# A change to a kernel

A Trainium2 kernel in raw Bass. Each change is traced through the code before it is run; then its result is given, and at the end why.

## The inputs

From the reference program:

~~~python
D_MODEL = 1024
BATCH = 1
SEQ = 256
DEPTH = 2
HEAD_DIM = 64
EPS = 1e-6
SWA_Q_HEADS = 8
SWA_KV_HEADS = 2
SWA_GROUP = SWA_Q_HEADS // SWA_KV_HEADS
WINDOW = 128
BLOCK = 128
SWA_WIDTH = SWA_Q_HEADS * HEAD_DIM
KV_WIDTH = SWA_KV_HEADS * HEAD_DIM
SSM_WIDTH = D_MODEL // 2
SSM_GROUP_CH = 16
SSM_GROUPS = SSM_WIDTH // SSM_GROUP_CH
SSM_STATE = 64
DT_MIN = 0.001
DT_MAX = 0.1
EVEN_IN = SWA_WIDTH + 2 * KV_WIDTH + SSM_WIDTH
EVEN_MIX = SWA_WIDTH + SSM_WIDTH
SB_HEADS = D_MODEL // HEAD_DIM
SB_WIDTH = SB_HEADS * HEAD_DIM
SB_BLOCK = 128
D_FF = -(-8 * D_MODEL // (3 * 256)) * 256
N_EVEN = (DEPTH + 1) // 2
N_ODD = DEPTH // 2
DEPTH_2 = 1
GLA_HEADS = 4
GLA_DK = 64
GLA_DV = 128
GLA_LOWRANK = 16
GLA_TAU = 16.0
GLA_CHUNK = 64
MOBA_HEADS = 8
MOBA_DH = 64
MOBA_BLOCK = 256
MOBA_TOPK = 3
MOBA_QCHUNK = 128
REL_BUCKETS = 32
REL_MAX_DIST = 128
MEM_LEN = 256
MEM_HEADS = 4
MEM_DH = 128
N_GROUPS = 4
EXPERTS_PER_GROUP = 8
N_EXPERTS = N_GROUPS * EXPERTS_PER_GROUP
def setup_inputs(seed=0):
    out = dict(first_inputs(seed))
    for name, value in second_inputs(seed + 1).items():
        if name != "x":
            out[name + "_2"] = value
    return out
def setup_inputs(seed=0):
    import zlib
    import numpy as np
    out = dict(_drawn_inputs(seed))
    spreads = {}
    factors = {'even_norm': 3.682,
     'q_norm': 5.761,
     'k_norm': 8.0,
     'sinks': 4.31,
     'ssm_a_re': 56.502,
     'ssm_c_im': 2.692,
     'ssm_b_glu': 8.0,
     'odd_norm': 2.729,
     'g_mem_2': 8.0,
     'g_mix_2': 3.109,
     'b_alpha_2': 3.601,
     'g_gla_head_2': 3.69,
     'g_cross_2': 8.0,
     'b_router_group_2': 28.896,
     'b_router_expert_2': 57.288,
     'g_final_2': 8.057,
     'g_moe_2': 8.0,
     'w_router_group_2': 2.77,
     'w_router_expert_2': 2.835}
    for name, (base, spread) in spreads.items():
        noise = np.random.default_rng([zlib.crc32(name.encode()), seed]).standard_normal(out[name].shape)
        drawn = base * np.exp(spread * noise) if base else spread * noise
        out[name] = __import__('jax').numpy.asarray(drawn.astype(out[name].dtype))
    for name, factor in factors.items():
        out[name] = (out[name] * factor).astype(out[name].dtype)
    return out
~~~

## The kernel

This version passes the check below. Parts that the changes do not touch are left out, as marked.

~~~python
from contextlib import ExitStack
import math
import numpy as np
import concourse.bass as bass
from concourse import mybir
F32 = mybir.dt.float32
F32R = mybir.dt.float32r
I32 = mybir.dt.int32
U32 = mybir.dt.uint32
ALU = mybir.AluOpType
ACT = mybir.ActivationFunctionType
AX = mybir.AxisListType
P = 128
T = 256
D = 1024
# ... lines 16 to 32 left out
RING = 6
# ... lines 34 to 44 left out
EXPERT_SLAB = (7, 2, 3, 6, 4, 5, 8, 9, 10, 11, 0, 1)
STREAM = [("u", 2), ("kv", 1), ("q", 2), ("glu", 1), ("even_out_a", 2), ("even_out_b", 2), ("ffn0", 3 * FFN_UNITS),
          ("odd_q0", 2), ("odd_k0", 2), ("odd_v0", 2), ("odd_q1", 2), ("odd_k1", 2), ("odd_v1", 2),
          ("odd_out", 4), ("ffn1", 3 * FFN_UNITS),
          ("g_q", 1), ("g_k", 1), ("g_v", 2), ("g_r", 2), ("m_q", 2), ("m_k", 2), ("m_v", 2),
          ("z", 8), ("proj_g", 2), ("proj_m", 2), ("mix_out", 4),
# ... lines 51 to 56 left out
SPLIT_NAMES = (["ffn0"] + [f"odd_{c}{half}" for half in range(2) for c in "qkv"]
               + ["ffn1", "g_q", "g_k", "g_v", "g_r", "m_q", "m_k", "m_v", "z", "mem_k", "c_q", "mem_v"])
# ... lines 59 to 63 left out
VA = ["v", "a"]
ATTENTION = [("_s", ["v"] * 8), ("_pt", VA * 4), ("_o", ["v", "a"])]
def attention_tiles(name):
    return [(name + part, who) for part, who in ATTENTION]
TILE_PLAN = ([("cols", ["v"]), ("norm0", VA * 2), ("u", ["a"] * 2), ("ssm_c", ["v"] * 2), ("ssm_w", ["a"] * 8),
              ("kv", ["a"]), ("q", ["a"]), ("ssm_k", ["a"]), ("q", ["a"]), ("swa_qT", ["a"] * 2), ("swa_kT", ["v"]),
              ("swa_s", ["v"] * 8)]
             + [("glu", ["a"] * 2), ("swa_pt", VA * 4), ("swa_o", VA), ("norm1", ["v"] * 4), ("norm2", ["v"] * 4), ("odd_q0", ["v"] * 2), ("odd_k0", ["v"] * 2), ("sb0_s", ["v"] * 8), ("odd_v0", VA),
# ... lines 72 to 82 stand in the diff
TILE_NO, TILE_WHO, TILE_COUNT = {}, [], {}
for _name, _who in TILE_PLAN:
    for _w in _who:
# ... lines 86 to 89 left out
ROW_NORM = {0: 0, 1: 8, 2: 16, 3: 24, 4: 32, 6: 40, 7: 48, 5: 56}
ROW_LOADS, MISC_LOADS = 17, 9
RESIDUAL_NO = {"even_out": 0, "ffn0": 1, "odd_out": 2, "ffn1": 3, "mix_out": 4, "c_out": 5, "moe": 6}
# ... lines 93 to 100 stand in the diff
    exact = REL_BUCKETS // 2
    nf = np.maximum(n, 1).astype(np.float32)
    large = exact + (np.log(nf / exact) / math.log(REL_MAX_DIST / exact) * (REL_BUCKETS - exact)).astype(np.int32)
# ... lines 104 to 107 left out
        self.engine, self.sem, self.count = engine, sem, 0
    def mark(self, instruction):
        self.count += 1
        instruction.then_inc(self.sem, 1)
        return self.count
    def done(self, instruction):
        self.engine.wait_ge(self.sem, self.mark(instruction))
def build(nc, a, out):
    with ExitStack() as ctx:
# ... lines 117 to 122 left out
        def sem(name):
            return ctx.enter_context(nc.semaphore(name))
        ring_byte = next_byte()
        ring = sb("ring", [P, SLABS, PIECE])
        X = sb("X", [P, 2, D])
        XN = sb("XN", [P, 2, D])
        HT_byte = next_byte()
        HT = sb("HT", [P, KT, T])
        MT = sb("MT", [P, KT, T])
        ident = sb("ident", [P, P])
# ... lines 133 to 141 left out
        router_b = sb("router_b", [P, 36])
# ... lines 143 to 148 left out
        ms = sb("ms", [P, 36])
# ... lines 150 to 154 left out
        def at(first, *shape):
            n = int(np.prod(shape))
            assert first + n <= ARENA
            v = arena[:, first:first + n]
            if len(shape) == 2:
                return v.rearrange("p (a b) -> p a b", a=shape[0])
            if len(shape) == 3:
                return v.rearrange("p (a b c) -> p a b c", a=shape[0], b=shape[1])
            return v
# ... lines 164 to 180 left out
        yT = XN[:, 0, :].rearrange("p (a b) -> p a b", a=4)
        G = [XN[:, i, :].rearrange("p (t c) -> p t c", c=CHUNKS) for i in range(2)]
# ... lines 183 to 195 left out
        oq, ok, ov = at(0, 8, T), at(2048, 8, T), at(4096, 2, D)
        S1, A1, R1 = at(6144, 8, 384), at(9216, 8, 384), at(12288, 8, 384)
        g_q, g_k, g_v, g_r = at(0, 2, T), at(512, 2, T), at(1024, 2, 512), at(2048, 2, 512)
        m_q, m_k, m_v = at(3072, 4, T), at(4096, 4, T), at(5120, 2, 512)
        g_la, g_b, g_d1, g_d2 = at(6144, 2, T), at(6656, 2, T), at(7168, 2, T), at(7680, 2, T)
        g_x = [at(8192 + 512 * i, 2, T) for i in range(4)]
        g_kl, g_att, g_st, g_o = at(10240, 2, T), at(10752, 2, 4, P), at(11776, 2, 3, P), at(12544, 2, 4, P)
        g_gain = at(13568, 512)
        alrT = at(14080, T)
        S2, PT2 = at(6144, 8, 384), at(9216, 8, 384)
        g_osq = at(14336, 2, 4, P)
        sig = [at(c, 2, T) for c in (15360, 15872, 0, 512, 1024, 1536, 2048, 2560)]
        ptmp = at(10240, 2, 512)
# ... lines 209 to 215 stand in the diff
        HT_hi, HT_lo = sb_over("HT_hi", [P, KT, T], ring_byte, PIECE * RING), sb_over("HT_lo", [P, KT, T], HT_byte, 0)
        HTm_hi, HTm_lo = sb_over("HTm_hi", [P, KT, T], arena_byte, 9216), sb_over("HTm_lo", [P, KT, T], arena_byte, 7168)
        HB_hi, HB_lo = (sb_over("HB_hi", [P, 2, 512], arena_byte, 15360),
                        sb_over("HB_lo", [P, 2, 512], arena_byte, 10240))
        mGT, mS, mSW, mSWT = at(0, KT, P), at(1024, 2, P), at(1280, 2, P), at(1536, T)
        mHT, mY = at(1792, 4, P), at(2816, D)
        mE, mG, mH = at(3840, 2 * UNIT), at(5200, 2 * UNIT), at(5712, 2 * UNIT)
        mRK, mAS = at(4608, 2, N_EXPERTS), at(4672, 2, N_EXPERTS)
        earlier, ones, slot_no = at(4736, P), at(4864, P), at(4992, TEAM, SLOTS)
        need = at(5120, 16)
        rounds_i = need[:, 15:16].bitcast(I32)
        gfin = at(13312, D)
        rt = at(6480, 256)
        spare = [at(11264, PIECE), at(14336, PIECE), at(7168, PIECE), at(9216, PIECE),
                 MT[:, :, :].rearrange("p a b -> p (a b)"), HT[:, :, :].rearrange("p a b -> p (a b)")]
        BT = XN[:, :, :].rearrange("p a (h k) -> p (a h) k", k=T)
# ... lines 232 to 241 left out
        bias_stored, bias_loaded = sem("bias_stored"), sem("bias_loaded")
# ... lines 243 to 245 left out
        bank_full = sem("bank_full")
        emptied = {"v": sem("vector_emptied"), "a": sem("scalar_emptied")}
        mean_sq, normed = sem("mean_square_ready"), sem("normed_ready")
# ... lines 249 to 266 left out
        swa_qn = sem("swa_qk_normed")
        scored, expd, probs = sem("scores_ready"), sem("exp_ready"), sem("probs_ready")
# ... lines 269 to 274 stand in the diff
        gla_st, gla_out = sem("gla_states_ready"), sem("gla_out_ready")
        merged = sem("merged_ready")
# ... lines 277 to 290 left out
        def full_count(name, i):
            return TILE_NO[(name, i)] + 1
# ... lines 293 to 297 left out
        def open_tile(pe, name, i):
            n = TILE_NO[(name, i)]
            if n >= 4:
                pe.wait_ge(emptied[TILE_WHO[n - 4]], TILE_WHO[:n - 3].count(TILE_WHO[n - 4]))
            return bank(name, i)
        def full_tile(eng, name, i):
            eng.wait_ge(bank_full, full_count(name, i))
            return bank(name, i)
        def wait_emptied(eng, name, i):
            who, n = emptied_count(name, i)
            eng.wait_ge(emptied[who], n)
# ... lines 309 to 333 left out
        def _(sp):
            def load(k, src, t=0, it=None):
# ... lines 336 to 339 left out
                dst = ring[:, k % RING, :].rearrange("p (k c) -> p k c", k=n)
                sp.dma_start(dst, src).then_inc(loaded[k % RING], 16)
# ... lines 342 to 372 left out
            def moe():
# ... lines 374 to 376 left out
                def put(g, k, src):
# ... lines 378 to 380 left out
                    if team0 and SLABS <= k < SLABS + EXTRA:
                        n = k - SLABS
                        if n < 2:
                            sp.wait_ge(normed, 12)
# ... lines 385 to 388 left out
                        else:
                            sp.wait_ge(bank_full, full_count("router", 0))
# ... lines 391 to 402 left out
                    dst = ring[:, EXPERT_SLAB[slot], :].rearrange("p (k c) -> p k c", k=src.shape[1])
                    sp.dma_start(dst, src).then_inc(expert_loaded[slot], 16)
# ... lines 405 to 425 left out
            for tb in range(2):
                sp.dma_start(X[:, tb, :], a["x"][0, tb * P:(tb + 1) * P, :]).then_inc(x_loaded[tb], 16)
# ... lines 428 to 440 left out
            sp.dma_start(router_b[:, 0:4], a["b_router_group_2"][0].partition_broadcast(P)).then_inc(misc_loaded, 16)
            sp.dma_start(router_b[:, 4:36], a["b_router_expert_2"][0].partition_broadcast(P)).then_inc(misc_loaded, 16)
# ... lines 443 to 468 left out
            for tb in range(2):
                sp.wait_ge(fin, tb + 1)
                sp.dma_start(out[0, tb * P:(tb + 1) * P, :], XN[:, tb, :]).then_inc(out_stored, 16)
            sp.wait_ge(out_stored, 32)
        @block.gpsimd
        def _(pool):
# ... lines 475 to 534 left out
            pool.wait_ge(bank_full, full_count("ssm_c", 1))
            o.done(pool.tensor_copy(decay, ssm[:, 9, :].unsqueeze(2).to_broadcast([P, STATE_TILES, CHUNKS])))
# ... lines 537 to 539 left out
            for t, x, y in zip(wtmp, (1, 0), (0, 1)):
# ... lines 541 to 548 left out
            for b, lo, hi in bucket_ranges():
                pool.tensor_copy(bias_row[:, T - 1 - hi:T - lo], relT[:, b:b + 1].to_broadcast([8, hi - lo + 1]))
            o.done(pool.memset(bias_row[:, 383:384], NEG))
            pool.dma_start(bias_dram, bias_row[:, :].unsqueeze(1).to_broadcast([8, P, 384])).then_inc(bias_stored, 16)
            hd = qkv[:, :, 0:640].rearrange("p b (h d) -> p b h d", d=64)
            pool.wait_ge(swa_r, 1)
            for tb in range(2):
                r = sm[:, 140 + 10 * tb:150 + 10 * tb].unsqueeze(2).to_broadcast([P, 10, 64])
# ... lines 557 to 560 left out
                    o.mark(pool.tensor_copy(kdup[:, tb, :, 64 * half:64 * half + 64],
                                                  qkv[:, tb, 512:640].rearrange("p (k d) -> p k d", k=2)))
            pool.wait_ge(g_order, o.count)
# ... lines 564 to 570 stand in the diff
                .then_inc(gain_loaded, 16)
            pool.wait_ge(bank_full, full_count("g_oT", 1))
            pool.dma_start(mem_raw, a["mem_2"][0].rearrange("(b p) d -> p b d", p=P)).then_inc(mem_loaded, 16)
            pool.wait_ge(normed, 16)
# ... lines 575 to 582 left out
        def _(act):
# ... lines 584 to 590 left out
            def norm_sq(n, src):
                for tb in range(2):
# ... lines 593 to 598 left out
                    act.activation(XN[:, tb, :], src[:, tb, :], ACT.Square, scale=1.0 / 32,
                                   accum_out=ms[:, 2 * n + tb:2 * n + tb + 1]).then_inc(mean_sq, 1)
            def norm_columns(n, dst=HT):
                for i in (1, 3):
                    b = full_tile(act, f"norm{n}", i)
                    for kk in range(2):
                        kt = 2 * i + kk
                        ins = act.activation(dst[:, kt, :], b[:, kk * T:(kk + 1) * T], ACT.Copy,
                                             scale=cols[:, ROW_NORM[n] + kt:ROW_NORM[n] + kt + 1])
                    ins.then_inc(emptied["a"], 1)
            def empty(name, i, dst, rearr=None, scale=1.0, n=512):
                b = full_tile(act, name, i)[:, 0:n]
                if rearr:
                    b = b.rearrange("p (a b) -> p a b", a=rearr)
                act.activation(dst, b, ACT.Copy, scale=scale).then_inc(emptied["a"], 1)
            def softmax_exp(name, S, heads, spans, scale=1.0):
                act.wait_ge(scored, ATT[name] + 1)
                for k, (c0, c1) in enumerate(spans):
                    for h in range(heads):
                        i = k * heads + h
                        ins = act.activation(S[:, h, c0:c1], S[:, h, c0:c1], ACT.Exp, bias=sm[:, 16 + i:17 + i],
                                             scale=scale, accum_out=sm[:, 32 + i:33 + i])
# ... lines 621 to 624 left out
            def norm_columns_split(n, hi=HT_hi):
                for i in range(4):
                    b = full_tile(act, f"norm{n}", i)
                    for kk in range(2):
                        kt = 2 * i + kk
                        ins = act.activation(hi[:, kt, :], b[:, kk * T:(kk + 1) * T], ACT.Copy,
                                             scale=cols[:, ROW_NORM[n] + kt:ROW_NORM[n] + kt + 1])
                    ins.then_inc(ht_hi, 1)
            def piece_hi_part(name, n, it=None):
                k = FIRST_PIECE[name] + n
                h = SPLIT_NO[k]
                turn = 16 * (k // RING + 1)
                act.wait_ge(loaded[k % RING], turn if it is None else it * (16 * LOOP_PIECES // RING) + turn)
                if h >= HI_SLABS:
                    used = SPLIT_PIECES[h - HI_SLABS] + 1
                    act.wait_ge(piece_used, used if it is None else it * LOOP_PIECES + used)
                act.activation(piece_hi[:, h % HI_SLABS, :], ring[:, k % RING, :], ACT.Copy).then_inc(hi_made, 1)
            def glu(layer):
                base = layer * FFN_UNITS
                def unit(u, pieces, it=None):
                    act.wait_ge(gate_scaled, base + u + 1 if it is None else it * 4 + (base + u + 1))
                    act.activation(GE[:, u % 2, :], GH[:, u % 2, :], ACT.Exp, scale=-1.0).then_inc(gate_exp, 1)
# ... lines 647 to 656 left out
            act.activation(dt_rows.rearrange("j (g n) -> j g n", g=2), log_dt.unsqueeze(2).to_broadcast([16, 2, STATES]),
                           ACT.Exp).then_inc(s_dt, 1)
            act.wait_ge(s_th, 1)
            act.activation(ssm[:, 9, :], ssm[:, 3, :], ACT.Exp, scale=float(CHUNK))
            act.activation(ssm[:, 4, :], ssm[:, 3, :], ACT.Exp).then_inc(s_decay, 1)
# ... lines 662 to 671 left out
            def input_weights(tiles):
                for i in tiles:
                    part, g = i // 2 % 2, 2 * (i // 4) + i % 2
                    b = full_tile(act, "ssm_w", i).rearrange("p (a b) -> p a b", a=4)
                    act.activation(W1T[:, part, 4 * g:4 * g + 4, :], b, ACT.Copy).then_inc(emptied["a"], 1)
            act.wait_ge(s_ph, 1)
            act.activation(Es, Es, ACT.Sin, scale=-2 * 3.1415925)
            act.activation(Ec, Ec, ACT.Sin, scale=-2 * 3.1415925, bias=half_pi).then_inc(s_tab, 1)
# ... lines 680 to 715 left out
            act.nop().then_inc(emptied["a"], 1)
# ... lines 717 to 731 left out
            for half in range(2):
                act.wait_ge(s_gel, half + 1)
                act.activation(MT[:, 4 + 2 * half:6 + 2 * half, :], MT[:, 2 * half:2 * half + 2, :], ACT.Exp,
                               scale=-1.0).then_inc(s_gele, 1)
# ... lines 736 to 739 left out
            for i in range(2):
# ... lines 741 to 744 left out
                ins.then_inc(emptied["a"], 1)
# ... lines 746 to 758 left out
            piece_hi_part("odd_v0", 0)
            piece_hi_part("odd_v0", 1)
            piece_hi_part("odd_q1", 0)
            piece_hi_part("odd_q1", 1)
            for half in range(2):
# ... lines 764 to 766 left out
                o.done(act.activation(A1, A1, ACT.Exp, scale=-1.0))
                act.activation(A1, A1, ACT.Ln, bias=one[:, 0:1]).then_inc(expd, 1)
                if half == 0:
                    piece_hi_part("odd_k1", 0)
                b = full_tile(act, f"odd_v{half}", 1)
                act.wait_ge(normed, 6)
                for tb in range(2):
                    ins = act.activation(ov[:, tb, 512 * half + 256:512 * half + 512], b[:, tb * 256:tb * 256 + 256],
                                         ACT.Copy, scale=ms[:, 22 + tb:23 + tb])
                ins.then_inc(emptied["a"], 1)
                if half == 0:
                    piece_hi_part("odd_k1", 1)
                    piece_hi_part("odd_v1", 0)
                act.wait_ge(probs, ATT[name] + 1)
                act.activation(S1, S1, ACT.Exp).then_inc(expd, 1)
                if half == 0:
                    piece_hi_part("odd_v1", 1)
                pt_odd(name, A1, 384)
                empty(name + "_o", 1, MT[:, 4 * half + 2:4 * half + 4, :], 2)
            for n in range(4):
                piece_hi_part("ffn1", n)
            norm_columns_split(3)
            norm_sq(3, X)
            glu(1)
# ... lines 791 to 815 stand in the diff
            o.done(act.activation(g_d1, g_d1, ACT.Exp, scale=-1.0))
            act.activation(g_d2, g_d1, ACT.Ln, bias=one[:, 0:1]).then_inc(gla_l, 1)
            act.wait_ge(gla_d, 1)
            act.activation(g_x[0], g_d1, ACT.Exp, scale=1.0 / GLA_TAU)
            act.activation(g_x[1], g_d1, ACT.Exp, scale=-1.0 / GLA_TAU)
            act.activation(g_x[2], g_d2, ACT.Exp, scale=1.0 / GLA_TAU)
            act.activation(ssm[:, 21, 0:8], g_b.rearrange("p a (n c) -> p (a n) c", c=GLA_CHUNK)[:, :, GLA_CHUNK - 1],
                           ACT.Exp, scale=1.0 / GLA_TAU)
# ... lines 824 to 832 stand in the diff
            for odd in range(2):
                b = full_tile(act, "g_o", odd).rearrange("p (b h v) -> p b h v", b=2, h=2)
                for tb in range(2):
                    ins = act.activation(g_o[:, tb, odd::2, :], b[:, tb], ACT.Copy)
                ins.then_inc(emptied["a"], 1)
# ... lines 838 to 840 left out
            empty("moba_o", 1, MT[:, 6:8, :], 2)
            empty("g_oT", 1, MT[:, 2:4, :], 2)
            gates((6, 7))
            norm_sq(5, mem_raw)
            for name in ("mem_k", "c_q"):
                for i in range(2):
                    piece_hi_part(name, i)
            norm_columns_split(5, HTm_hi)
            norm_sq(6, X)
            empty("mem_k", 1, c_k[:, 2:4, :], 2)
            norm_columns_split(6)
            for i in range(2):
                piece_hi_part("mem_v", i)
            empty("c_q", 1, c_q[:, 2:4, :], 2)
            softmax_exp("c", S3, 4, ((0, T), (T, 2 * T)), scale=float(P) ** -0.5).then_inc(expd, 1)
# ... lines 856 to 863 stand in the diff
                act.activation(q[:, 60:64], q[:, 0:4], ACT.Exp, bias=q[:, 64:65], accum_out=q[:, 65:66])
                act.activation(q[:, 66:67], q[:, 67:68], ACT.Exp).then_inc(rt_exp, 1)
            def gathered(g):
                act.wait_ge(m_gathered, g + 1)
                for kt in range(4):
                    ins = act.activation(mGT[:, kt, :], ps[:, 0, kt * P:(kt + 1) * P], ACT.Copy,
                                         scale=moe_gain[:, kt:kt + 1])
                ins.then_inc(m_gt["a"], 1)
            def turned(g):
                act.wait_ge(m_turned, g + 1)
                act.activation(mSWT, ps[:, 6, 0:T], ACT.Copy).then_inc(m_swt, 1)
# ... lines 875 to 877 left out
            def team(g, it, look):
                act.wait_ge(m_gate, g + 1)
                act.activation(mE, ps[:, 2, :], ACT.Exp, scale=-1.0).then_inc(m_exp, 1)
                act.wait_ge(m_h_turned, g + 1)
                act.activation(mHT, ps[:, 7, :].rearrange("p (a b) -> p a b", a=4), ACT.Copy).then_inc(m_ht, 1)
                act.wait_ge(m_y_full, g + 1)
                act.activation(mY[:, 0:512], ps[:, 4, :], ACT.Copy).then_inc(m_y["a"], 1)
# ... lines 885 to 889 left out
            norm_sq(8, X)
        @block.tensor
        def _(pe):
# ... lines 893 to 896 left out
            def norm(n, wait=True):
                banks = [open_tile(pe, f"norm{n}", i) for i in range(4)]
                fillers = FILLERS.get(n, (0, 0))
# ... lines 900 to 912 stand in the diff
                    pe.transpose(ps[:, 4, 0:P], ident[:, :], ident[:, :])
                if wait:
                    wait_all_emptied(pe, f"norm{n}")
            def spread_roots(n):
                pe.wait_ge(root_rows, RAW_NORMS.index(n) + 1)
                for tb in range(2):
                    ins = pe.matmul(ps[:, 4, tb * P:(tb + 1) * P], roots[n][0][:, tb, :], ident[:, :], start=True, stop=True)
                ins.then_inc(root_full, 1)
            def feature_major(name, count, src=HT, kts=8, first=0):
                per = 2048 // kts // P
                for i in range(first, first + count):
                    w = piece(FIRST_PIECE[name] + i, kts)
                    for half in range(per // 2):
# ... lines 926 to 933 left out
                        ins.then_inc(bank_full, 1)
                pe.wait_ge(bank_full, full_count(name, (first + count) * (per // 2) - 1))
                pe.nop().then_inc(piece_used, 1)
            def token_major(name, count, src=HT, first=0):
                for i in range(first, first + count):
# ... lines 939 to 946 left out
                    ins.then_inc(bank_full, 1)
                pe.wait_ge(bank_full, full_count(name, first + count - 1))
# ... lines 949 to 979 left out
            def feature_major_split(name, count, hi=HT_hi, lo=HT_lo, first=0, after=None):
                for i in range(first, first + count):
# ... lines 982 to 992 left out
                    ins.then_inc(bank_full, 1)
                pe.wait_ge(bank_full, full_count(name, first + count - 1))
                pe.nop().then_inc(piece_used, 1)
            def token_major_split(name, count, hi=HT_hi, lo=HT_lo):
                for i in range(count):
# ... lines 998 to 1006 left out
                    ins.then_inc(bank_full, 1)
                pe.wait_ge(bank_full, full_count(name, count - 1))
# ... lines 1009 to 1051 left out
            def scores(name, q, k, heads=range(8)):
                for h in heads:
                    b = open_tile(pe, name + "_s", h)
                    pe.matmul(b[:, 0:T], q(h)[:, P:T], k(h)[:, 0:T], start=True, stop=True)
                    pe.matmul(b[:, T:384], q(h)[:, 0:P], k(h)[:, 0:P], start=True, stop=True).then_inc(bank_full, 1)
            def turn_probs(name, S, ready, heads=range(8)):
                pe.wait_ge(ready[0], ready[1])
                for h in heads:
# ... lines 1060 to 1062 left out
                    ins.then_inc(bank_full, 1)
            def weighted_values(name, PT, v):
                for t in range(2):
# ... lines 1066 to 1073 left out
                    ins.then_inc(bank_full, 1)
# ... lines 1075 to 1079 left out
            pe.transpose(bank("cols", 0)[:, P:P + 16], dt_rows, ident[0:16, 0:16]).then_inc(bank_full, 1)
# ... lines 1081 to 1083 left out
            for i in range(2):
# ... lines 1085 to 1087 left out
                ins.then_inc(bank_full, 1)
            for i in range(8):
# ... lines 1090 to 1095 left out
                ins.then_inc(bank_full, 1)
# ... lines 1097 to 1120 left out
            ins.then_inc(bank_full, 1)
# ... lines 1122 to 1133 left out
            for i in range(2):
# ... lines 1135 to 1139 left out
                ins.then_inc(bank_full, 1)
# ... lines 1141 to 1144 left out
            ins.then_inc(bank_full, 1)
# ... lines 1146 to 1162 left out
            spread_roots(2)
# ... lines 1164 to 1180 left out
            output_done("odd_out")
            norm(3, wait=False)
# ... lines 1183 to 1188 stand in the diff
            b = open_tile(pe, "g_alr", 0)
            for part in (HT_hi, HT_lo):
# ... lines 1191 to 1193 left out
            ins.then_inc(bank_full, 1)
            wait_emptied(pe, "g_alr", 0)
            b = open_tile(pe, "g_a", 0)
            for hp in range(2):
                ins = pe.matmul(b[:, hp * T:(hp + 1) * T], alpha_w[:, hp * P:(hp + 1) * P], alrT[0:16, :],
                                start=True, stop=True)
            ins.then_inc(bank_full, 1)
            feature_major_split("m_q", 2)
            feature_major_split("m_k", 2)
            token_major_split("m_v", 2)
# ... lines 1204 to 1206 left out
            for tb in range(2):
                for hp in range(2):
                    ins = pe.transpose(b[:, tb * T + hp * P:tb * T + (hp + 1) * P], g_x[2][:, hp, tb * P:(tb + 1) * P],
                                       ident[:, :])
            ins.then_inc(bank_full, 1)
            for odd in range(2):
# ... lines 1213 to 1219 left out
                ins.then_inc(bank_full, 1)
            wait_emptied(pe, "g_kT", 0)
            for t, chunks in enumerate(((0, 2), (1,))):
# ... lines 1223 to 1232 left out
                ins.then_inc(bank_full, 1)
            pe.wait_ge(gla_st, 1)
            wait_all_emptied(pe, "g_att")
            for odd in range(2):
# ... lines 1237 to 1248 left out
                ins.then_inc(bank_full, 1)
# ... lines 1250 to 1255 left out
            for i in range(2):
                b = open_tile(pe, "g_oT", i)
# ... lines 1258 to 1261 left out
                ins.then_inc(bank_full, 1)
            wait_all_emptied(pe, "g_oT")
# ... lines 1264 to 1287 left out
            for h in range(MEM_HEADS):
# ... lines 1289 to 1292 left out
                ins.then_inc(bank_full, 1)
            token_major_split("mem_v", 2, HTm_hi, HTm_lo)
            pe.wait_ge(probs, 5)
            for h in range(MEM_HEADS):
# ... lines 1297 to 1301 left out
                ins.then_inc(bank_full, 1)
            wait_all_emptied(pe, "mem_v")
            for t in range(2):
# ... lines 1305 to 1311 left out
                ins.then_inc(bank_full, 1)
# ... lines 1313 to 1320 left out
            ins.then_inc(bank_full, 1)
# ... lines 1322 to 1330 left out
            pe.matmul(b[:, 64:96], ones, mAS[:, 1, :], start=False, stop=True).then_inc(bank_full, 1)
# ... lines 1332 to 1430 left out
        def _(ve):
# ... lines 1432 to 1440 left out
            def norm(n, src):
                y = ms[:, 18 + 2 * n:20 + 2 * n]
                ve.wait_ge(mean_sq, 2 * n + 2)
                rsqrt(ms[:, 2 * n:2 * n + 2], y)
                if n in RAW_NORMS:
                    ve.nop().then_inc(normed, 2)
                    ve.tensor_copy(roots[n][0], y.unsqueeze(2).to_broadcast([P, 2, P])).then_inc(root_rows, 1)
                    return
                for tb in range(2):
                    ve.tensor_scalar(XN[:, tb, :], src[:, tb, :], y[:, tb:tb + 1], None, ALU.mult).then_inc(normed, 1)
            def keep_roots(n):
                ve.wait_ge(root_full, RAW_NORMS.index(n) + 1)
                o.done(ve.tensor_copy(roots[n][1], ps[:, 4, 0:T]))
            def norm_columns(n, dst=HT):
                for i in (0, 2):
                    b = full_tile(ve, f"norm{n}", i)
                    for kk in range(2):
                        kt = 2 * i + kk
                        ins = ve.tensor_scalar(dst[:, kt, :], b[:, kk * T:(kk + 1) * T],
                                               cols[:, ROW_NORM[n] + kt:ROW_NORM[n] + kt + 1], None, ALU.mult)
                    ins.then_inc(emptied["v"], 1)
            def empty(name, i, dst, rearr=None, scale=None, n=512):
                b = full_tile(ve, name, i)[:, 0:n]
                if rearr:
                    b = b.rearrange("p (a b) -> p a b", a=rearr)
                if scale is None:
                    ve.tensor_copy(dst, b).then_inc(emptied["v"], 1)
                else:
                    ve.tensor_scalar(dst, b, scale, None, ALU.mult).then_inc(emptied["v"], 1)
# ... lines 1470 to 1481 left out
            def masked_scores(name, S, mask, heads=range(8)):
                for h in heads:
# ... lines 1484 to 1487 left out
                    ins.then_inc(emptied["v"], 1)
                ve.wait_ge(emptied["v"], emptied_count(name + "_s", heads[-1])[1])
# ... lines 1490 to 1514 left out
            def norm_columns_split(n, hi=HT_hi, lo=HT_lo):
                for i in range(4):
                    b = full_tile(ve, f"norm{n}", i)
                    col = lambda kt: cols[:, ROW_NORM[n] + kt:ROW_NORM[n] + kt + 1]
                    ve.wait_ge(ht_hi, 4 * SPLIT_NORMS.index(n) + i + 1)
                    for kk in range(2):
                        kt = 2 * i + kk
                        ins = ve.scalar_tensor_tensor(lo[:, kt, :], b[:, kk * T:(kk + 1) * T], col(kt),
                                                      hi[:, kt, :].bitcast(F32), ALU.mult, ALU.subtract)
                    ins.then_inc(emptied["v"], 1)
            def piece_lo_part(name, n, it=None):
                k = FIRST_PIECE[name] + n
                h = SPLIT_NO[k]
                ve.wait_ge(hi_made, h + 1 if it is None else it * LOOP_PIECES + (h + 1))
                ve.tensor_tensor(piece_lo[k % RING][:, :], ring[:, k % RING, :],
                                 piece_hi[:, h % HI_SLABS, :].bitcast(F32), ALU.subtract).then_inc(split, 1)
# ... lines 1531 to 1567 left out
            ve.tensor_reduce(parity, ident.rearrange("p (a b c) -> p b a c", a=4, b=2), AX.XY, ALU.add).then_inc(s_par, 1)
# ... lines 1569 to 1571 left out
            ve.tensor_copy(cols[:, 0:ROWS], b[:, 0:ROWS]).then_inc(emptied["v"], 1)
            ve.wait_ge(emptied["v"], 1)
# ... lines 1574 to 1647 left out
            ve.wait_ge(bank_full, full_count("norm0", 3))
# ... lines 1649 to 1665 left out
            for i, sign in enumerate((1.0, -1.0)):
# ... lines 1667 to 1670 left out
                ve.tensor_scalar(W2[i][:, :, 0, :], b, sign, None, ALU.mult).then_inc(emptied["v"], 1)
# ... lines 1672 to 1758 left out
            def qk(name, dst, half, scale=1.0):
                for i in range(2):
                    b = full_tile(ve, f"{name}{half}", i).rearrange("p (a t) -> p a t", a=2)
                    ve.scalar_tensor_tensor(dst[:, 4 * half + 2 * i:4 * half + 2 * i + 2, :], b, scale,
                                            roots[2][1].unsqueeze(1).to_broadcast([P, 2, T]), ALU.mult, ALU.mult)\
                        .then_inc(emptied["v"], 1)
# ... lines 1765 to 1772 left out
            for half in range(2):
# ... lines 1774 to 1776 left out
                if half == 0:
                    piece_lo_part("odd_q1", 0)
                    piece_lo_part("odd_q1", 1)
                b = full_tile(ve, f"odd_v{half}", 0).rearrange("p (a c) -> p a c", a=2)
                ve.tensor_tensor(ov[:, :, 512 * half:512 * half + 256], b,
                                 ms[:, 22:24].unsqueeze(2).to_broadcast([P, 2, 256]), ALU.mult).then_inc(emptied["v"], 1)
                ve.wait_ge(expd, 2 + 2 * half)
                o.done(ve.scalar_tensor_tensor(flat(A1), flat(S1), 0.0, flat(A1), ALU.max, ALU.add))
                if half == 0:
                    piece_lo_part("odd_k1", 0)
                    piece_lo_part("odd_k1", 1)
# ... lines 1788 to 1792 left out
                if half == 0:
                    piece_lo_part("odd_v1", 0)
                    qk("odd_q", oq, 1, 0.125)
                    piece_lo_part("odd_v1", 1)
                    qk("odd_k", ok, 1)
                pt_even(name, A1, 384)
                empty(name + "_o", 0, MT[:, 4 * half:4 * half + 2, :], 2)
            for n in range(4):
                piece_lo_part("ffn1", n)
            add_residual(2)
            norm_columns_split(3)
            norm(3, X)
            glu(1)
# ... lines 1806 to 1821 stand in the diff
                                       cols[:, ROW_BALPHA + hp:ROW_BALPHA + hp + 1], None, ALU.add)
            ins.then_inc(emptied["v"], 1)
            wait_emptied(ve, "g_a", 0)
            ve.nop().then_inc(gla_y, 1)
            for i in range(2):
                piece_lo_part("m_k", i)
            ve.wait_ge(r_exp, 1)
            re = at(14336, 2, 512)
            o.done(ve.tensor_scalar(re, re, 1.0, None, ALU.add))
# ... lines 1831 to 1837 stand in the diff
            fl = lambda v: v.rearrange("p a b -> p (a b)")
            o.done(ve.scalar_tensor_tensor(fl(g_la), fl(g_la), 0.0, fl(g_d2), ALU.min, ALU.subtract))
# ... lines 1840 to 1843 left out
            ch = lambda v: v.rearrange("p a (n c) -> p (a n) c", c=GLA_CHUNK)
            mid = ch(g_b)[:, :, GLA_CHUNK // 2 - 1:GLA_CHUNK // 2].to_broadcast([P, 8, GLA_CHUNK])
# ... lines 1846 to 1851 stand in the diff
                ins = ve.tensor_tensor(x, x, s, ALU.mult)
            ins.then_inc(gla_in, 1)
            empty("g_kT", 0, g_kl, 2)
            ve.wait_ge(v_order, o.count)
            for odd in range(2):
                b = full_tile(ve, "g_att", odd)
# ... lines 1858 to 1860 left out
                ins.then_inc(emptied["v"], 1)
            b1 = full_tile(ve, "g_kv", 1)
# ... lines 1863 to 1869 left out
            for hp in range(2):
                ve.scalar_tensor_tensor(g_st[:, hp, 2, :], g_st[:, hp, 1, :], ssm[:, 21, 4 * hp + 2:4 * hp + 3],
                                        b02[:, hp * 256 + P:hp * 256 + 2 * P], ALU.mult, ALU.add)\
                    .then_inc(emptied["v"], 1)
# ... lines 1874 to 1881 left out
            for tb in range(2):
                o.mark(ve.tensor_reduce(sm[:, 100 + 4 * tb:104 + 4 * tb], gsq[:, tb], AX.X, ALU.add))
# ... lines 1884 to 1887 left out
            maxima(S2, 8, spans)
            for i in range(4, 6):
# ... lines 1890 to 1895 stand in the diff
                o.mark(ve.tensor_tensor(g_o[:, tb], g_o[:, tb], r, ALU.mult))
            ve.wait_ge(v_order, o.count)
            ve.wait_ge(gain_loaded, 16)
            for tb in range(2):
                o.mark(ve.tensor_tensor(g_o[:, tb], g_o[:, tb], gg, ALU.mult))
# ... lines 1901 to 1917 stand in the diff
                sigmoid(4 + i)
            wait_emptied(ve, "proj_g", 3)
            for i in range(4):
                b = full_tile(ve, "proj_m", i).rearrange("p (a b) -> p a b", a=2)
                t = ptmp[:, i % 2, :].rearrange("p (a b) -> p a b", a=2)
                ve.tensor_tensor(t, b, sig[4 + i], ALU.mult).then_inc(emptied["v"], 1)
                wait_emptied(ve, "proj_m", i)
# ... lines 1925 to 1927 left out
            for i in range(2):
                piece_lo_part("mem_k", i)
            norm(5, mem_raw)
            for i in range(2):
                piece_lo_part("c_q", i)
            add_residual(4)
            norm_columns_split(5, HTm_hi, HTm_lo)
            norm(6, X)
            empty("mem_k", 0, c_k[:, 0:2, :], 2)
            norm_columns_split(6)
            for i in range(2):
                piece_lo_part("mem_v", i)
            empty("c_q", 0, c_q[:, 0:2, :], 2)
            for h in range(MEM_HEADS):
                empty("c_s", h, S3[:, h, :])
            wait_emptied(ve, "c_s", 3)
            spans = ((0, T), (T, 2 * T))
            maxima(S3, 4, spans, scale=float(P) ** -0.5)
            empty("mem_v", 0, c_v[:, :, 0:256], 2)
            normalise(S3, 4, spans, 7)
# ... lines 1948 to 1955 stand in the diff
                for step in steps:
                    for q in qs:
                        o.mark(step(q))
                ve.wait_ge(v_order, o.count)
# ... lines 1960 to 1967 stand in the diff
            both(lambda q: ve.max_index(idx(q), q[:, 68:76], q[:, 0:8]))
            both(lambda q: ve.tensor_scalar(q[:, 64:65], q[:, 68:69], -1.0, None, ALU.mult),
# ... lines 1970 to 2002 left out
            ve.tensor_reduce(need[:, 0:1], b[:, 64:96], AX.X, ALU.max).then_inc(emptied["v"], 1)
# ... lines 2004 to 2069 left out
            for tb in range(2):
                ve.wait_ge(normed, 18)
                ve.tensor_tensor(XN[:, tb, :], XN[:, tb, :], gfin, ALU.mult).then_inc(fin, 1)
# ... lines 2073 to 2093 left out
~~~

## The check

Each version is built for the chip and then run in the instruction-level simulator with its race detector on. The run must end, and the outputs must be finite and agree with the reference within bounds. A version can fail by a data race, a semaphore race, a deadlock, NaN or inf, wrong values, a read of memory that it has not written, or a refusal by the build. The simulator fills memory that was never written with NaN and refuses most reads of bytes that still belong to an earlier tile. The race detector takes semaphore waits and drains, with what follows from them, as order. Queue order serves between TensorE's matmuls and transposes, except in the row-tile case below; on another engine it does not order a compute instruction's write after an earlier compute instruction's read, whatever the distance. It also counts as data races, when nothing orders them, two engines on one PSUM bank and 32-partition quadrant, reads included; two matmuls from different row tiles of one tiling mode into one bank and quadrant; and two Pool instructions in which different Q7 cores both read or both write the same 16 partitions, the cores being counted from each operand's start partition. A wait on an engine's compute instruction covers its earlier compute instructions. Most reads of SBUF or PSUM bytes last written under another tensor's name are refused, padding included.

## Change 1, to the kernel above

~~~diff
--- before.py
+++ after.py
@@ -72,11 +72,11 @@
                 ("odd_q1", ["v"] * 2), ("odd_k1", ["v"] * 2), ("sb0_pt", VA * 4), ("sb0_o", VA), ("sb1_s", ["v"] * 8), ("odd_v1", VA),
                 ("sb1_pt", VA * 4), ("sb1_o", VA)]
              + [("norm3", ["v"] * 4), ("norm4", ["v"] * 4),
-                ("g_q", ["a"]), ("g_k", ["a"]), ("g_v", ["a"] * 2), ("g_r", ["a"] * 2), ("g_alr", ["v"]),
-                ("g_a", ["v"]), ("m_q", ["a"] * 2), ("m_k", ["a"] * 2), ("m_v", ["a"] * 2), ("z", ["a"] * 2),
+                ("g_q", ["v"]), ("g_k", ["v"]), ("g_v", ["a"] * 2), ("g_r", ["a"] * 2), ("g_alr", ["v"]),
+                ("g_a", ["v"]), ("m_q", ["v"] * 2), ("m_k", ["v"] * 2), ("m_v", ["a"] * 2), ("z", ["v"] * 2),
                 ("g_kT", ["v"]), ("g_att", ["v"] * 2), ("g_kv", ["v"] * 2), ("g_o", ["a"] * 2)]
-             + [("moba_s", ["v"] * 8), ("z", ["a"] * 4), ("moba_pt", VA * 4), ("moba_o", VA),
-                ("g_oT", VA), ("z", ["a"] * 2), ("proj_g", ["v"] * 4), ("proj_m", ["v"] * 4),
+             + [("moba_s", ["v"] * 8), ("z", ["v"] * 4), ("moba_pt", VA * 4), ("moba_o", VA),
+                ("g_oT", VA), ("z", ["v"] * 2), ("proj_g", ["v"] * 4), ("proj_m", ["v"] * 4),
                 ("norm5", ["v"] * 4), ("mem_k", VA), ("norm6", ["v"] * 4), ("c_q", VA),
                 ("c_s", ["v"] * 4), ("mem_v", VA), ("c_pt", VA * 2), ("c_o", VA), ("norm7", VA * 2),
                 ("router", ["v"]), ("rank", ["v"])])
@@ -93,8 +93,8 @@
 ROW_D, ROW_BGLU, ROW_BALPHA, ROW_QN, ROW_KN, ROW_ARE, ROW_AIM, ROWS = 64, 68, 72, 74, 75, 76, 92, 108
 ROW_MOE, COLS = ROWS, ROWS + KT
 ROUTE_FILLERS = 60, 28
-FILLERS = {4: (48, 6), 7: (48, 6)}
-RAW_NORMS = (1, 2, 3)
+FILLERS = {}
+RAW_NORMS = (1, 2, 3, 4)
 RESIDUALS_BEFORE = {1: 1, 2: 2, 3: 3, 4: 4, 6: 5, 7: 6, 8: 7}
 def bucket_ranges():
     n = np.arange(T)
@@ -209,7 +209,7 @@
         mem_raw = at(12288, 2, D)
         HTm = at(7168, KT, T)
         c_q, c_k, c_v, S3, PT3 = at(0, 4, T), at(1024, 4, T), at(2048, 2, 512), at(3072, 4, 512), at(5120, 4, 512)
-        roots = {n: (at(0 if n != 2 else 15616, 2, P), at(256 if n != 2 else 15872, T)) for n in RAW_NORMS}
+        roots = {n: (at(c, 2, P), at(c + 256, T)) for n, c in zip(RAW_NORMS, (0, 15616, 0, 16384))}
         GE, GH, HB = at(8192, 2, 512), at(9216, 2, 512), at(10240, 2, 512)
         piece_hi = sb_over("piece_hi", [P, HI_SLABS, PIECE], ring_byte, PIECE * (SLABS - HI_SLABS))
         piece_lo = [sb_over(f"piece_lo{i}", [P, PIECE], ring_byte, PIECE * i) for i in range(RING)]
@@ -269,6 +269,7 @@
         gla_y, gla_l, gla_d, gla_e, gla_in = (sem("gla_gate_arg"), sem("gla_log"), sem("gla_decay_args"),
                                                sem("gla_decays"), sem("gla_operands_ready"))
         hi_made, split = sem("piece_hi_made"), sem("piece_split")
+        z_exp = sem("gate_exponentials")
         root_rows, root_full, gate_scaled = sem("root_rows_ready"), sem("roots_on_all_rows"), sem("gate_scaled")
         ht_hi, gu_read = sem("tokens_hi_made"), sem("gate_up_read")
         s_y_read = sem("ssm_outputs_read")
@@ -564,7 +565,7 @@
             pool.nop().then_inc(swa_qn, 1)
             pool.dma_start(moe_gain, a["g_moe_2"][0].rearrange("(p k) -> p k", k=KT)).then_inc(moe_gain_loaded, 16)
             pool.wait_ge(bias_stored, 16)
-            pool.wait_ge(bank_full, full_count("norm4", 3))
+            pool.wait_ge(mean_sq, 10)
             pool.dma_start(BT, bass.AP(bias_dram.tensor, offset=P - 1, ap=[[383, P], [P * 384, 8], [1, T]]))\
                 .then_inc(bias_loaded, 16)
             pool.dma_start(g_gain, a["g_gla_head_2"][0].rearrange("h v -> (h v)").partition_broadcast(P))\
@@ -791,25 +792,29 @@
             piece_hi_part("g_q", 0)
             piece_hi_part("g_k", 0)
             piece_hi_part("g_v", 0)
+            norm_columns_split(4)
             norm_sq(4, X)
-            norm_columns_split(4)
+            act.wait_ge(normed, 10)
+            def empty_scaled(name, i, dst):
+                b = full_tile(act, name, i)
+                for tb in range(2):
+                    ins = act.activation(dst[:, tb, 256 * i:256 * i + 256], b[:, tb * 256:tb * 256 + 256], ACT.Copy,
+                                         scale=ms[:, 26 + tb:27 + tb])
+                ins.then_inc(emptied["a"], 1)
             piece_hi_part("g_v", 1)
-            empty("g_q", 0, g_q, 2, scale=0.125)
             piece_hi_part("g_r", 0)
-            empty("g_k", 0, g_k, 2)
             piece_hi_part("g_r", 1)
             for name, dst, later in (("g_v", g_v, "m_q"), ("g_r", g_r, "m_k")):
                 for i in range(2):
-                    empty(name, i, dst[:, :, 256 * i:256 * i + 256], 2)
+                    empty_scaled(name, i, dst)
                     piece_hi_part(later, i)
             wait_emptied(act, "g_r", 1)
             act.activation(at(14336, 2, 512), g_r, ACT.Exp, scale=-1.0).then_inc(r_exp, 1)
-            for name, dst, sc, later, n in (("m_q", m_q, 0.125, "m_v", 0), ("m_k", m_k, 1.0, "z", 0)):
+            for later in ("m_v", "z"):
                 for i in range(2):
-                    empty(name, i, dst[:, 2 * i:2 * i + 2, :], 2, scale=sc)
-                    piece_hi_part(later, n + i)
+                    piece_hi_part(later, i)
             for i in range(2):
-                empty("m_v", i, m_v[:, :, 256 * i:256 * i + 256], 2)
+                empty_scaled("m_v", i, m_v)
                 piece_hi_part("z", 2 + i)
             act.wait_ge(gla_y, 1)
             o.done(act.activation(g_d1, g_la, ACT.Abs))
@@ -824,9 +829,8 @@
             act.activation(g_x[3], g_b, ACT.Exp, scale=1.0 / GLA_TAU).then_inc(gla_e, 1)
             def gates(tiles):
                 for i in tiles:
-                    b = full_tile(act, "z", i)
-                    act.activation(sig[i], b.rearrange("p (a b) -> p a b", a=2), ACT.Exp, scale=-1.0)\
-                        .then_inc(emptied["a"], 1)
+                    wait_emptied(act, "z", i)
+                    act.activation(sig[i], sig[i], ACT.Exp, scale=-1.0).then_inc(z_exp, 1)
                     if i < 4:
                         piece_hi_part("z", 4 + i)
             gates((0, 1))
@@ -856,8 +860,8 @@
             empty("mem_v", 1, c_v[:, :, 256:512], 2)
             pt_odd("c", PT3, 512, 4)
             empty("c_o", 1, MT[:, 2:4, :], 2)
+            norm_columns(7)
             norm_sq(7, X)
-            norm_columns(7)
             for tb in range(2):
                 act.wait_ge(rt_arg, tb + 1)
                 q = rt[:, 128 * tb:128 * tb + 128]
@@ -900,13 +904,13 @@
                 for _ in range(fillers[0]):
                     pe.transpose(banks[0][:, 0:P], ident[:, :], ident[:, :])
                 for tb in range(2):
-                    if n in RAW_NORMS:
+                    if n in RAW_NORMS or n == 7:
                         pe.wait_ge(residual, 2 * RESIDUALS_BEFORE[n] - 1 + tb)
                     else:
                         pe.wait_ge(normed, 2 * n + tb + 1)
                     for kt in range(KT):
                         c = (kt % 2) * T + tb * P
-                        ins = pe.transpose(banks[kt // 2][:, c:c + P], (X if n in RAW_NORMS else XN)[:, tb, kt * P:(kt + 1) * P], ident[:, :])
+                        ins = pe.transpose(banks[kt // 2][:, c:c + P], (X if n in RAW_NORMS or n == 7 else XN)[:, tb, kt * P:(kt + 1) * P], ident[:, :])
                         if tb == kt % 2 == 1:
                             ins.then_inc(bank_full, 1)
                 for _ in range(fillers[1]):
@@ -1183,6 +1187,7 @@
             glu(1)
             norm(4, wait=False)
             feature_major_split("g_q", 1, after="norm4")
+            spread_roots(4)
             feature_major_split("g_k", 1)
             token_major_split("g_v", 2)
             token_major_split("g_r", 2)
@@ -1806,16 +1811,23 @@
             piece_lo_part("g_q", 0)
             piece_lo_part("g_k", 0)
             add_residual(3)
+            norm_columns_split(4)
             norm(4, X)
-            norm_columns_split(4)
+            def by_root(name, i, dst, scale=1.0):
+                b = full_tile(ve, name, i).rearrange("p (a t) -> p a t", a=2)
+                ve.scalar_tensor_tensor(dst, b, scale, roots[4][1].unsqueeze(1).to_broadcast([P, 2, T]), ALU.mult, ALU.mult)\
+                    .then_inc(emptied["v"], 1)
             piece_lo_part("g_v", 0)
+            keep_roots(4)
+            by_root("g_q", 0, g_q, 0.125)
             piece_lo_part("g_v", 1)
+            by_root("g_k", 0, g_k)
             o.mark(ve.memset(g_att, 0.0))
             for name in ("g_r", "m_q"):
                 for i in range(2):
                     piece_lo_part(name, i)
             b = full_tile(ve, "g_alr", 0)
-            ve.tensor_copy(alrT[0:16, :], b[0:16, 0:T]).then_inc(emptied["v"], 1)
+            ve.tensor_tensor(alrT[0:16, :], b[0:16, 0:T], roots[4][1][0:16, :], ALU.mult).then_inc(emptied["v"], 1)
             b = full_tile(ve, "g_a", 0)
             for hp in range(2):
                 ins = ve.tensor_scalar(g_la[:, hp, :], b[:, hp * T:(hp + 1) * T],
@@ -1831,7 +1843,11 @@
             o.done(ve.reciprocal(re, re))
             c = o.mark(ve.tensor_tensor(re, re, g_r, ALU.mult))
             for i in range(2):
+                by_root("m_q", i, m_q[:, 2 * i:2 * i + 2, :], 0.125)
+            for i in range(2):
                 piece_lo_part("m_v", i)
+            for i in range(2):
+                by_root("m_k", i, m_k[:, 2 * i:2 * i + 2, :])
             for i in range(4):
                 piece_lo_part("z", i)
             ve.wait_ge(gla_l, 1)
@@ -1846,6 +1862,8 @@
             end = ch(g_b)[:, :, GLA_CHUNK - 1:GLA_CHUNK].to_broadcast([P, 8, GLA_CHUNK])
             ve.tensor_tensor(ch(g_d1), ch(g_b), mid, ALU.subtract)
             ve.tensor_tensor(ch(g_d2), end, ch(g_b), ALU.subtract).then_inc(gla_d, 1)
+            for i in range(2):
+                by_root("z", i, sig[i])
             ve.wait_ge(gla_e, 1)
             wait_emptied(ve, "g_k", 0)
             for x, s in zip(g_x, (g_q, g_k, g_k, g_q)):
@@ -1890,6 +1908,8 @@
                 piece_lo_part("z", i)
             ve.wait_ge(head_sq, 1)
             rsqrt(sm[:, 100:108], sm[:, 140:148])
+            for i in (2, 3):
+                by_root("z", i, sig[i])
             normalise(S2, 8, spans, 6)
             for tb in range(2):
                 r = sm[:, 140 + 4 * tb:144 + 4 * tb].unsqueeze(2).to_broadcast([P, 4, P])
@@ -1901,17 +1921,20 @@
             ve.wait_ge(v_order, o.count)
             ve.tensor_tensor(g_o.rearrange("p b h v -> p b (h v)"), g_o.rearrange("p b h v -> p b (h v)"), re,
                              ALU.mult).then_inc(gla_out, 1)
-            for i in range(6, 8):
-                piece_lo_part("z", i)
+            for i in range(4, 6):
+                by_root("z", i, sig[i])
+                piece_lo_part("z", 2 + i)
             pt_even("moba", PT2, 384)
             empty("moba_o", 0, MT[:, 4:6, :], 2)
             empty("g_oT", 0, MT[:, 0:2, :], 2)
             def sigmoid(i):
-                wait_emptied(ve, "z", i)
+                ve.wait_ge(z_exp, i + 1)
                 o.done(ve.tensor_scalar(sig[i], sig[i], 1.0, None, ALU.add))
                 o.done(ve.reciprocal(sig[i], sig[i]))
             for i in range(4):
                 sigmoid(i)
+                if i % 2:
+                    by_root("z", 6 + i // 2, sig[6 + i // 2])
             for i in range(4):
                 b = full_tile(ve, "proj_g", i).rearrange("p (a b) -> p a b", a=2)
                 ve.tensor_tensor(HT[:, 2 * i:2 * i + 2, :], b, sig[i], ALU.mult).then_inc(emptied["v"], 1)
@@ -1948,8 +1971,8 @@
             pt_even("c", PT3, 512, 4)
             empty("c_o", 0, MT[:, 0:2, :], 2)
             add_residual(5)
+            norm_columns(7)
             norm(7, X)
-            norm_columns(7)
             rb = full_tile(ve, "router", 0)
             qs = [rt[:, 128 * tb:128 * tb + 128] for tb in range(2)]
             def both(*steps):
@@ -1960,8 +1983,10 @@
             idx = lambda q: q[:, 76:84].bitcast(U32)
             for tb, q in enumerate(qs):
                 o.mark(ve.memset(q[:, 4:8], NEG))
-                o.mark(ve.tensor_tensor(q[:, 0:4], rb[:, 64 * tb:64 * tb + 4], router_b[:, 0:4], ALU.add))
-                o.mark(ve.tensor_tensor(q[:, 8:40], rb[:, 64 * tb + 4:64 * tb + 36], router_b[:, 4:36], ALU.add))
+                y = ms[:, 32 + tb:33 + tb]
+                o.mark(ve.scalar_tensor_tensor(q[:, 0:4], rb[:, 64 * tb:64 * tb + 4], y, router_b[:, 0:4], ALU.mult, ALU.add))
+                o.mark(ve.scalar_tensor_tensor(q[:, 8:40], rb[:, 64 * tb + 4:64 * tb + 36], y, router_b[:, 4:36],
+                                               ALU.mult, ALU.add))
             ve.wait_ge(v_order, o.count)
             ve.nop().then_inc(emptied["v"], 1)
             both(lambda q: ve.max(q[:, 68:76], q[:, 0:8]))
~~~

### Trace

1. The diff in order, effects only.
- TILE_PLAN: g_q, g_k, m_q, m_k and all eight z tiles move from "a" to "v".
- FILLERS emptied; RAW_NORMS gains 4.
- roots[4] takes arena columns 16384 (2xP) and 16640 (T); roots[1..3] keep 0, 15616, 0.
- New semaphore z_exp.
- Pool's BT load waits `mean_sq` 10 instead of norm4 full.
- ScalarE: column split before `norm_sq(4)`; g_v, g_r, m_v scaled by `ms[:, 26+tb]`; gates exponentiate sig in place; `norm_columns(7)` before `norm_sq(7)`.
- TensorE: norms 4 and 7 transpose X; `spread_roots(4)` follows g_q.
- VectorE: `by_root` empties g_q, g_k, m_q, m_k, z; alrT scaled; sigmoid waits z_exp; router logits scaled by `ms[:, 32+tb]`.

2. Do the emptied counts still match? `open_tile` waits `TILE_WHO[:n - 3].count(...)`, so each engine must empty in plan order. Planned v order from norm4: norm4 x4, g_q, g_k, g_alr, g_a, m_q x2, m_k x2, z0, z1, g_kT, g_att x2, g_kv x2, moba_s x8, z2..z5, moba_pt, moba_o 0, g_oT 0, z6, z7, proj_g. VectorE code: split 4, by_root g_q, g_k, alrT, g_la, m_q, m_k, z0/z1 after gla_d, g_kT, g_att, g_kv; then z2, z3 before `normalise`, z4, z5 before `pt_even`, moba_o, g_oT, z6 after sigmoid(1), z7 after sigmoid(3). The same order. ScalarE keeps g_v, g_r, m_v, g_o, its moba_pt half, moba_o 1, g_oT 1: also the plan.

3. Norm 4 start-up: can it cycle? TensorE waits `residual` 7 and 8, given by `add_residual(3)`. Split 4 runs on both engines, then `norm_sq(4)` lifts mean_sq to 10. VectorE's `norm(4)` takes the raw branch: normed +2 (to 10), root_rows to 4. TensorE does g_q first, whose lo part precedes `add_residual(3)`, then `spread_roots(4)` waits root_rows 4. `keep_roots(4)` waits root_full 4. VectorE needs only `piece_lo_part("g_v", 0)` before that, and its hi part was made before the split. No cycle.

4. Bank 4: `spread_roots(4)` writes `ps[:, 4, ...]`. Root_rows comes after `add_residual(3)` on VectorE, so earlier reads there are covered. The later writer of an output, mix_out, follows merged work from VectorE after `keep_roots`. The product is y[j] on all rows, so by_root scales tokens along the free axis, as feature-major tiles need. Token-major g_v uses per-partition `ms[:, 26 + tb:27 + tb]`, and 18 + 2*4 = 26. It agrees.

5. Middle trip, m_q to z. ScalarE makes hi parts m_v0, m_v1, z0, z1 without emptying between; each waits only for `piece_used` of an older piece. m_q's lo parts precede g_alr; m_k's precede the `r_exp` wait. VectorE empties m_q, makes lo m_v, empties m_k, makes lo z0..z3. z2's hi part follows `empty_scaled("m_v", 0)`; m_v0 opens on m_q0 (four tiles back), already emptied, and m_v1 on m_q1. z0 opens on m_k0, z1 on m_k1, emptied before lo z0. HI_SLABS is left out, but every awaited use is older work that can proceed. Closed.

6. Readers of moved tiles. TensorE reads m_q, m_k in moba_s; opening z1 waits m_k1's emptying, which covers the earlier ones. VectorE reads g_q, g_k in `zip(g_x, (g_q, g_k, g_k, g_q))` behind `wait_emptied(ve, "g_k", 0)`, a wait on its own completed write. Legal and ordered.

7. Does sig overwrite something live? sig[2], sig[3] at 0 and 512 are g_q, g_k: VectorE read them itself, and its queue does not order a later write. The read ends in gla_in; g_kT's transposes read its product, and `empty("g_kT", ...)` waits their bank_full, so the order follows. sig[4], sig[5] at 1024..2048 are g_v: z4 full follows the g_kv and g_o matmuls on TensorE. sig[6], sig[7] at 2048..3072 are g_r: ScalarE's read is behind r_exp, VectorE's `re * g_r` is marked and waited by v_order. sig[0], sig[1] at 15360..16384 touch HB_hi, whose ffn1 readers precede norm4. re ends at 15360.

8. Gates. ScalarE waits z's v count, exponentiates in place, adds z_exp in order 0..7; sigmoid(i) waits i + 1. z6 is emptied after sigmoid(1), z7 after sigmoid(3), neither needing z_exp above 4; `gates((6, 7))` can then finish before sigmoid(6). Could z4 block? z4 is emptied after `normalise`, which needs ScalarE's moba exponentials. If the left-out lines 838 to 840 put tiles 4 and 5 before that softmax, the two engines would wait on each other. Those lines are not printed; with the softmax first, z4 is reached. It stays a risk, not a finding.

9. BT: it lies in XN. The old wait covered norm4's XN transposes; now XN is touched only by the two Squares, and mean_sq 10 is raised by both. That ScalarE work follows norm4's full tiles, so the g_gain load keeps its earlier cover too. mean_sq has one incrementer in the printed lines.

10. Norm 7. HT now holds X times gain; logits times `ms[:, 32]` (18 + 14) give the right value, bias added afterwards. `norm(7, X)` still writes normalised XN, and `gathered` applies moe_gain itself, so experts keep normalised tokens. TensorE no longer waits normed 16: is its later XN read ordered? The rank matmul reads mAS, formed by VectorE from the routing after those XN writes, and a wait on that work covers them. y is read in the same queue; `norm` itself uses y straight after rsqrt, whose completing lines are left out. XN's Square follows c_o, beyond norm6's transposes.

11. Operands: scalar_tensor_tensor has one PSUM tensor and one SBUF tensor; VectorE may take one PSUM input. The [P,1] y is a pointer scalar. alrT pairs partitions 0..15 with 0..15. All legal.

12. Space: roots[4] ends at 16896. `at` asserts against ARENA, whose value is left out; printed views reach 16384. Nothing printed overlaps 16384..16896, so the rows survive until z7. The total cannot be formed.

13. Weighing: counts, orders, aliases and algebra close in printed lines. Remaining doubts are ARENA and the place of the middle gates. The riskiest new access is sig[2] over g_q, closed by `empty("g_kT", 0, g_kl, 2)`. The forecast is a pass.

Verdict before the run: it passes the check (chance of passing: 77 in 100).

### Result

The version passed the check. It also gave the right result on a Trainium2 chip.

## Why change 1 passed

A near version failed with a data race:

~~~text
RaceCondition: Single-core race (core 0)
WRITE(XN) without proper synchronization with prior op WRITE(XN) that updates bias_loaded to 16, but this WRITE only waited on bias_loaded >= 0. The prior op is SDMA packets on SWDGE queue 0 (qPoolDynamic) engines 0,1,2,3,4,5,6,7,8,9,10,11,12,13,14,15 (#6 on engine 0).
Prior Instruction I-1258 :  PL DMACopy wait:S[bank_full]>=108 out=[dt.float32@XN_set:[[2048, 128], [256, 8], [1, 256]]] in=[dt.float32@bias_rows_set+127:[[383, 128], [49152, 8], [1, 256]]] queue=qPoolDynamic mode=Copy oob_is_err=True cce_op=AluOpType.bypass single_packet=False ant_dge_precooked=False  update:S[bias_loaded]+=16
[cut]
~~~

From that version to this one:

~~~diff
--- before.py
+++ after.py
@@ -566,5 +566,5 @@
             pool.dma_start(moe_gain, a["g_moe_2"][0].rearrange("(p k) -> p k", k=KT)).then_inc(moe_gain_loaded, 16)
             pool.wait_ge(bias_stored, 16)
-            pool.wait_ge(bank_full, full_count("norm4", 3))
+            pool.wait_ge(mean_sq, 10)
             pool.dma_start(BT, bass.AP(bias_dram.tensor, offset=P - 1, ap=[[383, P], [P * 384, 8], [1, T]]))\
                 .then_inc(bias_loaded, 16)
~~~

It holds because Pool's load of `BT` now waits for the last writes that norm 4 makes into `XN`. `BT` is a view of `XN`. While norm 4 still transposed `XN`, a full norm4 bank meant that both Squares and both normalised rows had been written, so `full_count("norm4", 3)` protected the load.

With 4 in `RAW_NORMS`, TensorE transposes `X` once `residual` allows it, and ScalarE runs `norm_columns_split(4)`, which waits for all four norm4 tiles, before `norm_sq(4, X)`. The two Squares, whose output is `XN[:, tb, :]`, therefore come after the event that the old wait named. VectorE's `norm(4, X)` takes the raw branch and no longer writes `XN`.

The near version's message shows the result: the DMA into `XN`, waiting `S[bank_full]>=108`, is the prior write, and a later write to `XN` waited only on `bias_loaded >= 0`. The second instruction is cut from the message; it is likely a norm 4 Square.

`pool.wait_ge(mean_sq, 10)` closes it. `norm_sq` raises `mean_sq` twice per norm, and VectorE's own wait for n = 4 is `2 * n + 2`, which is 10, so both Squares have completed before the DMA is issued. The deciding rule, that a DMA's write and an engine's write to the same bytes need an order made by semaphore waits or drains, comes from the message and the check's text.

The trace in hindsight. The forecast was right. Step 9 decided it: `XN` "is touched only by the two Squares, and mean_sq 10 is raised by both", and that work follows norm4's full tiles. The trace did not say that keeping the old wait would race, and it ranked `sig[2]` over `g_q` as riskier.

No step's conclusion is found false, but one sentence of step 5 is: the hi parts do not wait "only for `piece_used` of an older piece", since `piece_hi_part` first waits on `loaded[k % RING]`.

Step 8 left a possible mutual wait open over lines left out, and step 12 left ARENA open; the pass settles both. Steps 3 and 5 lean on piece and slab waits that are partly left out. Step 7 leans on a TensorE wait for `gla_in` before the g_kT transposes, which is not printed. Step 10 leans on the left-out end of `rsqrt`.

To carry over. When a normalisation is changed so that its transposes read the raw rows, check each wait that used the full transpose bank as a sign that the scratch buffer was finished. Here the Squares into `XN` moved after that event, so the overlaying DMA now waits on `mean_sq` instead.
